# A change to a kernel

A Trainium2 kernel in raw Bass. Each change is traced through the code before it is run; then its result is given, and at the end why.

## The inputs

From the reference program:

~~~python
D_MODEL = 2048
BATCH = 1
SEQ = 256
DEPTH = 1
DEC_BATCH = 8
DEC_SEQ = 4
PAST_LEN = 256
PAGE_SIZE = 128
MIX_WIDTH = D_MODEL
A_WIDTH = MIX_WIDTH // 2
HEAD_DIM = 128
A_HEADS = A_WIDTH // HEAD_DIM
A_KV_HEADS = 2
IDX_HEADS = 16
IDX_DIM = 64
TOPK_MAX = 256
ATT_BLOCK = 128
NUM_BUCKETS = 32
MAX_DISTANCE = 128
B_WIDTH = MIX_WIDTH // 4
B_HEADS = 4
B_DV = B_WIDTH // B_HEADS
B_DK = B_DV // 2
GATE_RANK = 16
GATE_TEMP = 16.0
GLA_CHUNK = 64
C_WIDTH = MIX_WIDTH - A_WIDTH - B_WIDTH
C_GROUPS = 4
C_GROUP_DIM = C_WIDTH // C_GROUPS
GMLP_CHUNK = 128
FF_DIM = ((8 * D_MODEL // 3 + 255) // 256) * 256
PLE_DIM = 256
EPS = 1e-6
PROJ_SIZES = (A_HEADS * HEAD_DIM, A_KV_HEADS * HEAD_DIM, A_KV_HEADS * HEAD_DIM,
              IDX_HEADS * IDX_DIM, IDX_DIM, IDX_HEADS,
              B_HEADS * B_DK, B_HEADS * B_DK, B_WIDTH, GATE_RANK, B_WIDTH,
              C_WIDTH, C_WIDTH)
PROJ_TOTAL = sum(PROJ_SIZES)
kernel_name = "hybrid_dsa_gla_gmlp_decode_step"
~~~

The reference program's inputs, by name, type and shape:

~~~text
x_prompt: float32 [1, 256, 2048]
x_sample: float32 [8, 4, 2048]
cache_k: float32 [1, 20, 128, 2, 128]
cache_v: float32 [1, 20, 128, 2, 128]
cache_idx_k: float32 [1, 20, 128, 64]
state_gla: float32 [1, 8, 4, 64, 128]
page_table: int32 [8, 2]
p_prompt: float32 [1, 1, 256, 256]
p_sample: float32 [1, 8, 4, 256]
g_mix: float32 [1, 2048]
w_in: float32 [1, 2048, 5216]
q_norm_g: float32 [1, 128]
k_norm_g: float32 [1, 128]
rel_bias: float32 [32, 8]
w_gate_b: float32 [1, 16, 256]
b_gate_b: float32 [1, 256]
g_out_b: float32 [1, 128]
g_v_c: float32 [1, 512]
w_spatial: float32 [1, 4, 128, 128]
b_spatial: float32 [1, 4, 128]
w_out: float32 [1, 2048, 2048]
g_ffn: float32 [1, 2048]
w_ffn_gate: float32 [1, 2048, 5632]
w_ffn_up: float32 [1, 2048, 5632]
w_ffn_down: float32 [1, 5632, 2048]
g_ple: float32 [1, 2048]
w_ple_gate: float32 [1, 2048, 2048]
w_ple_proj: float32 [1, 256, 2048]
~~~

## The kernel

This version passes the check below. Parts that the changes do not touch are left out, as marked.

~~~python
from contextlib import ExitStack, contextmanager
import numpy as np
import concourse.bass as bass
from concourse import mybir
F32 = mybir.dt.float32
F32R = mybir.dt.float32r
I32 = mybir.dt.int32
U32 = mybir.dt.uint32
ALU = mybir.AluOpType
ACT = mybir.ActivationFunctionType
AX = mybir.AxisListType
P = 128
D = 2048
KT = D // P
SEQ, NB, NS = 256, 8, 4
TS = NB * NS
T = SEQ + TS
HD, NH, NG = 128, 8, 2
# ... lines 19 to 23 left out
BH, BDK, BDV, RANK = 4, 64, 128, 16
FF, PLE = 5632, 256
EPS = 1e-6
GATE_TEMP = 16.0
NBUCKET, MAXDIST = 32, 128
ROW_Q, ROW_RB, ROW_UC, ROW_K, ROW_V, ROW_KI, ROW_KD, ROW_QI = 0, 8, 12, 16, 18, 20, 21, 22
ROW_QB, ROW_KB, ROW_VB, ROW_VC = 30, 32, 34, 38
# ... lines 31 to 37 left out
N_OUT = D // P
# ... lines 39 to 42 left out
NSLOT = 4
GK = KT + PLE // P
NEG, MARK, TOP, BIG = -3.0e38, float(np.float32(-3.39e38)), 3.0e38, 1.0e30
DMAX = PAST + NS - 1
NDIST = 388
# ... lines 48 to 51 left out
TIMETABLE = {
# ... lines 53 to 98 left out
    65: [("decayed", 0), ("level_s", 0)],
    66: [("gelu_v", 0), ("norm_sq", 5)],
    67: [("norm", 5), ("kd_nat", 0)],
    68: [("norm_sq", 6), ("state_p", 0)],
    69: [("norm", 6)],
    71: [("vn_nat", 0)],
# ... lines 105 to 119 stand in the diff
        out[name] = (rows, at, cols)
        at += cols
    return out, at
def constants():
    where, total = const_columns()
    c = np.zeros((P, total), np.float32)
    def put(name, a):
        rows, at, cols = where[name]
        c[:rows, at:at + cols] = np.asarray(a, np.float32).reshape(rows, cols)
    p = np.arange(P)
    put("ident", np.eye(P))
    s, t = p[:, None], p[None, :]
    put("lev", np.stack([(s // (2 * L) == t // (2 * L)) & (s % (2 * L) < L) & (t % (2 * L) >= L)
                         for L in LEVELS], 1))
    put("tril", s <= t)
    b, i = np.arange(TS) // NS, np.arange(TS) % NS
    same = b[:, None] == b[None, :]
    put("wsm", (s // NS == t // NS) & (s <= t))
    scan = np.ones((P, T))
    scan[:, 0] = 0
    scan[:, SEQ::NS] = 0
    put("scan", scan)
    z, e, j, tq = p // 64, p % 64 // 32, p % 32 // NS, p % NS
    put("e16", p[:, None] == (2 * j + e)[None, :])
    put("wbm", ((b[None, None, :] == 2 * np.arange(NB // 2)[None, :, None] + z[:, None, None])
                & (i[None, None, :] == tq[:, None, None])) * (ID ** -0.5 * IH ** -0.5))
    adm = same & (i[None, :] <= i[:, None])
    put("adm", np.tile(adm, (4, 1)))
    put("admneg", np.tile(np.where(adm, 0.0, NEG), (4, 1)))
    rb, rt, rh = np.arange(P) // 32, np.arange(P) % 32 // NH, np.arange(P) % NH
    pb, pi, own = p % TS // NS, p % NS, p // TS == p % TS // (2 * NS)
    put("ex", np.stack([own[:, None] & (pb[:, None] == (4 * x + rb)[None, :]) & (pi[:, None] == rt[None, :])
                        for x in range(2)], 1) * BIG)
    put("eb", (p[:, None] < 2 * TS) & (p[:, None] % TS == (rt * NH + rh)[None, :]))
    put("blk", (p % TS // NS)[:, None] == np.arange(NB)[None, :])
    dist = np.maximum(DMAX - np.arange(NDIST), 0)
    half = NBUCKET // 2
# ... lines 157 to 163 stand in the diff
        self.eng, self.sem, self.n = eng, sem, 0
    def __call__(self, ins):
        self.n += 1
        ins.then_inc(self.sem, 1)
        self.eng.wait_ge(self.sem, self.n)
    @contextmanager
    def each(self, i, count, per):
        base, k = self.n, [0]
        def link(ins):
            k[0] += 1
            ins.then_inc(self.sem, 1)
            self.eng.wait_ge(self.sem, i * per + (base + k[0]))
        yield link
        assert k[0] == per, (k[0], per)
        self.n = base + per * count
def build_layer(nc, a, o):
    es = ExitStack()
    with es:
        def sb(name, shape, dt=F32, ctx=es):
            return ctx.enter_context(nc.sbuf_tensor(name, shape, dt))
        sems = {}
        def S(name):
            if name not in sems:
                sems[name] = es.enter_context(nc.semaphore(name))
            return sems[name]
        RW = 9 * P
        raw = sb("w_raw", [P, NSLOT, RW])
        whi = sb("w_hi", [P, NSLOT, RW], F32R)
        wlo = sb("w_lo", [P, NSLOT, RW], F32R)
        ones = sb("ones", [P, P])
        ones_r = sb("ones_r", [P, P], F32R)
# ... lines 195 to 205 left out
        tmp1, tmp2, tmp3 = tmp[:, 0, :], tmp[:, 1, :], tmp[:, 2, :]
        epsc = sb("epsc", [P, 1])
        epsw = sb("epsw", [P, 1])
        x_hi = sb("x_hi", [P, KT, T], F32R)
        x_lo = sb("x_lo", [P, KT, T], F32R)
# ... lines 211 to 214 left out
        proj = sb("proj", [P, N_ROWS, T], ctx=proj_ctx)
        def beneath(name, shape):
            with ExitStack() as own:
                return sb(name, shape, F32R, ctx=own)
        choice_r = beneath("choice_r", [P, 3 * P])
        where, n_const = const_columns()
        consts = sb("consts", [P, n_const], ctx=proj_ctx)
        C = {n: consts[0:r, at:at + cols] for n, (r, at, cols) in where.items()}
        bias_p = sb("bias_p", [P, NH, SEQ], ctx=proj_ctx)
        bias_r = beneath("bias_r", [P, T])
        bias_s = sb("bias_s", [P, T], ctx=proj_ctx)
        bias_n = sb("bias_n", [2 * TS, NS], ctx=proj_ctx)
        vnat = sb("vnat", [P, 3, NG * HD], ctx=proj_ctx)
        wi_n = sb("wi_n", [P, 2, IH], ctx=proj_ctx)
        sc = sb("sc", [P, 2, SEQ], ctx=proj_ctx)
        top8 = sb("top8", [P, 8], ctx=proj_ctx)
        chosen_s = beneath("chosen_s", [P, T])
        sc_s = sb("sc_s", [P, T + 7], ctx=proj_ctx)
# ... lines 233 to 244 stand in the diff
        ix_ctx = ExitStack()
        rl = [sb(f"rl{tt}", [P, 4, P * (tt + 1)], ctx=ix_ctx) for tt in range(2)]
        rl_s = sb("rl_s", [P, NB // 2, T], ctx=ix_ctx)
# ... lines 248 to 254 stand in the diff
        soft_s = sb("soft_s", [P, T + 3 * P], ctx=proj_ctx)
        proj_ctx.close()
        x_f = proj[:, 0:KT, :]
        SQ = ROW_QI + 3
        qk = proj[:, ROW_QI:ROW_QI + 8, :].rearrange("p (z n r) t -> p z n r t", z=2, n=2)
# ... lines 260 to 270 left out
        def rows(first, last):
            return proj[:, first:last, :].rearrange("p a t -> p (a t)")
# ... lines 273 to 275 left out
        s0 = [rows(r, r + 4)[:, 0:8 * BDV].rearrange("p (b r v) -> p b r v", b=4, r=2) for r in (ROW_K, ROW_VC)]
        sqb = tmp[:, 0:2, :]
        kdT = bc[:, :, :]
        ob = dd[:, :, :, :].rearrange("p a r t -> p (a r) t")
        osq = lg2[:, :, :]
# ... lines 281 to 296 left out
        p_hi = m_hi[:, 2:4, :]
        p_lo = m_lo[:, 0:2, :]
        acc = es.enter_context(nc.psum_tensor("acc", [P, 2, 512], F32))
        px = es.enter_context(nc.psum_tensor("px", [P, 6, 512], F32))
# ... lines 301 to 307 left out
        stream, tile0, g0, n_tiles = {}, {}, 0, 0
        for name, n, parts, src, first in phases:
# ... lines 310 to 315 left out
        def chunk(name, i, c):
            g0, n, parts, src, first = stream[name]
# ... lines 318 to 325 left out
        def exists(name, i, c):
            g0, n, parts, src, first = stream[name]
            return name in following or not isinstance(i, int) or i * 2 * len(parts) + c < n * len(parts)
        def load_chunk(sp, name, i, c):
            G, slot, row, k0, kt, nth, src = chunk(name, i, c)
            at = k0 % (src.shape[2] // P)
            merged = src is a["w_in"] and row == MISC_TILE
            if not isinstance(G, int) or G >= NSLOT:
                sp.wait_ge(S("w_lo_done"), G - (NSLOT - 1))
            if merged:
                dst = raw[:, slot, 0:kt * P].rearrange("p (k n) -> p k n", n=P)
                low, high = [src[r, :, at * P:(at + kt) * P].rearrange("p (k n) -> p k n", n=P) for r in (MISC_TILE, KI_TILE)]
                sp.dma_start(dst[:, :, 0:ID], low[:, :, 0:ID]).then_inc(S(f"misc_loaded{slot}"), 16)
                sp.dma_start(dst[:, :, ID:P], high[:, :, ID:P]).then_inc(loaded[slot], 16)
# ... lines 340 to 342 left out
        def load_phase(sp, name):
            g0, n, parts, src, first = stream[name]
# ... lines 345 to 347 left out
        def split_hi(act, name, i, c):
# ... lines 349 to 352 left out
            if not isinstance(G, int) or G >= NSLOT:
                act.wait_ge(S("w_used"), G - (NSLOT - 1))
            nc.scalar.activation(whi[:, slot, 0:kt * P], raw[:, slot, 0:kt * P], ACT.Copy).then_inc(S("w_hi_done"), 1)
        def split_lo(dve, name, i, c):
            G, slot, row, k0, kt, nth, src = chunk(name, i, c)
            dve.wait_ge(S("w_hi_done"), G + 1)
            nc.vector.tensor_tensor(wlo[:, slot, 0:kt * P], raw[:, slot, 0:kt * P], whi[:, slot, 0:kt * P].bitcast(F32),
                                    ALU.subtract).then_inc(S("w_lo_done"), 1)
# ... lines 361 to 367 left out
        def tile_done(name, i, j):
            g0, n, parts, src, first = stream[name]
            return i * (2 * len(parts)) + (g0 + (j + 1) * len(parts))
# ... lines 371 to 378 left out
        def paced(eng, name, split, evict, start=0):
            rounds_ = stream[name][1] // 2
            with eng.Fori(start, rounds_ - 1) as i:
                paced_round(eng, name, split, evict, i)
            paced_round(eng, name, split, evict, rounds_ - 1)
        def row_of(ap, k):
            return ap[k] if isinstance(ap, list) else ap[:, k, :]
        def products(out, slot, k0, kt, m_hi_, m_lo_, first=True, last=True, at=0):
            for k in range(kt):
                w_h = whi[:, slot, (at + k) * P:(at + k + 1) * P]
                w_l = wlo[:, slot, (at + k) * P:(at + k + 1) * P]
                nc.tensor.matmul(out, w_h, row_of(m_hi_, k0 + k), start=first and k == 0, stop=False)
                nc.tensor.matmul(out, w_h, row_of(m_lo_, k0 + k), start=False, stop=False)
                ins = nc.tensor.matmul(out, w_l, row_of(m_hi_, k0 + k), start=False, stop=last and k == kt - 1)
            return ins
# ... lines 394 to 403 left out
        def norm_sums(n):
            bank = 0 if n < 5 else 2
            return px[:, bank:bank + 2, :].rearrange("p b t -> p (b t)")
        levels = [P] + LEVELS
        def index_bank(tt):
# ... lines 409 to 414 stand in the diff
        def blocks(ap, n):
            L, w = levels[n], (T if levels[n] <= NS // 2 else SEQ)
            v = ap[:, :, 0:w].rearrange("p r (b l) -> p r b l", l=2 * L)
            return v[:, :, :, 0:L], v[:, :, :, L:2 * L], w // (2 * L), L
        @block.sync
        def _(sp):
            for k0, k1, parts in BEGIN:
                sp.dma_start(x_f[:, k0:k1, :], a["xT"][:, k0:k1, :]).then_inc(S(f"x_loaded{k0}"), 16)
                for t, c in parts:
                    sp.dma_start(quarter(raw, t, c), a["w_in"][SOURCE[t], :, 4 * c * P:4 * (c + 1) * P])\
                        .then_inc(loaded[2 * (c // 2) + t] if c % 2 else S(f"w_quarter{t}{c}"), 16)
            sp.dma_start(small[:, 0:9], a["small"]).then_inc(S("small_loaded"), 16)
# ... lines 427 to 433 stand in the diff
                load_chunk(sp, "in", c // NSLOT, c % NSLOT)
                if c == 3 * NSLOT + 1:
                    sp.wait_ge(S("acc_read"), kept(ROW_KI))
                    sp.dma_start(proj[0:ID, ROW_KD, :], proj[ID:P, ROW_KI, :]).then_inc(S("ki_copied"), 16)
            load_phase(sp, "out")
            for hf in range(HALVES):
                load_phase(sp, f"up{hf}")
                if hf == 0:
                    sp.dma_start(p_f[:, :, :], a["pT"]).then_inc(S("p_loaded"), 16)
                load_phase(sp, f"down{hf}")
            load_phase(sp, "ple")
            for m0, m1 in ((0, 8), (8, 12), (12, 14), (14, 15)):
                sp.wait_ge(S("y_ready"), m1)
                sp.dma_start(o["yT"][:, m0:m1, :], h[:, m0:m1, :]).then_inc(S("y_stored"), 16)
            for c, done, n in ((0, S("y_first"), 1), (T // 2, S("y_ready"), N_OUT)):
                sp.wait_ge(done, n)
                sp.dma_start(o["yT"][:, N_OUT - 1, c:c + T // 2], h[:, N_OUT - 1, c:c + T // 2]).then_inc(S("y_stored"), 16)
            sp.wait_ge(S("y_stored"), 16 * 6)
        @block.gpsimd
        def _(pool):
            link = Steps(pool, S("pool_step"))
            nc.gpsimd.memset(epsc[:, :], EPS)
            nc.gpsimd.memset(ones[:, :], 1.0).then_inc(S("ones_ready"), 1)
# ... lines 457 to 462 stand in the diff
            nc.gpsimd.dma_start(pages[:, :], a["pages"]).then_inc(S("pages_loaded"), 16)
            pool.wait_ge(S("pages_loaded"), 16)
            def page(b, n):
                return pool.value_load(pages[0:1, b * NPG + n:b * NPG + n + 1], min_val=0, max_val=NPOOL - 1)
            pool.wait_ge(S("x_ready"), KT)
# ... lines 468 to 472 left out
            def read_bias(dst, first, rows_, keys):
                src = bass.AP(tensor=table.tensor, offset=first, ap=[[NDIST - 1, rows_], [NCOPY * NDIST, NH], [1, keys]])
# ... lines 475 to 497 left out
            pool.wait_ge(S("att_zero"), 1)
# ... lines 499 to 522 left out
            def distances(n):
# ... lines 524 to 529 left out
                nc.gpsimd.tensor_tensor(d2, b2, mid, ALU.subtract).then_inc(S("d_level"), 1)
# ... lines 531 to 547 left out
            pool.dma_start(s0[0], a["state"][:, 0:4, :, :]).then_inc(S("s0_loaded"), 16)
# ... lines 549 to 552 left out
            pool.dma_start(s0[1], a["state"][:, 4:8, :, :]).then_inc(S("s0_loaded"), 16)
            pool.wait_ge(S("kdn_ready"), 1)
            pool.wait_ge(S("level_s_read"), 1)
            nc.gpsimd.tensor_tensor(kdm, kdn_s.unsqueeze(1).broadcast_to([P, NB, BDK]),
                                    C["blk"].unsqueeze(2).broadcast_to([P, NB, BDK]), ALU.mult).then_inc(S("kdm_ready"), 1)
# ... lines 558 to 560 left out
            pool.dma_start(o["gla_s"][:, 0:4, :, :], s0[0]).then_inc(S("state_stored"), 16)
# ... lines 562 to 567 left out
            pool.dma_start(o["gla_s"][:, 4:8, :, :], s0[1]).then_inc(S("state_stored"), 16)
            for nth, name in enumerate(["out", f"down{HALVES - 1}"]):
                pool.wait_ge(S("ms_mm"), nth + 1)
                link(nc.gpsimd.memset(ssq[:, :], 0.0))
                with pool.Fori(0, KT) as m, link.each(m, KT, 1) as lk:
# ... lines 573 to 576 left out
                    pool.wait_ge(S("ssq_added"), m + (nth * KT + 1))
        @block.scalar
        def _(act):
            link = Steps(act, S("act_step"))
# ... lines 581 to 585 left out
            def keep_raw(t):
                act.wait_ge(S("w_used"), 6 if t == 2 else 3 + t)
# ... lines 588 to 592 left out
            for k0, k1, parts in BEGIN:
# ... lines 594 to 596 left out
                for t, c in parts:
                    act.wait_ge(loaded[2 * (c // 2) + t] if c % 2 else S(f"w_quarter{t}{c}"), 16)
                    done, _ = quarter_hi(t, c)
                    A(quarter(whi, t, c), quarter(raw, t, c), ACT.Copy).then_inc(done, 4 if (t, c) == (1, 3) else 1)
            split_hi(act, "in", 1, 0)
            split_hi(act, "in", 1, 1)
            for c in range(2):
                A(proj[:, SQ + 8 * c:SQ + 8 * c + 8, :], x_f[:, 8 * c:8 * c + 8, :], ACT.Square).then_inc(S("x_sq"), 1)
# ... lines 605 to 612 left out
            act.wait_ge(S("consts_loaded"), 32)
# ... lines 614 to 616 left out
            def bias_out(_):
                act.wait_ge(S("btab_ready"), 1)
                act.dma_start(table, btab[:, :].unsqueeze(1).broadcast_to([NH, NCOPY, NDIST])).then_inc(S("table_written"), 16)
            def index(q):
                act.wait_ge(S("idx_mm"), q + 1)
                for tt in range(2):
                    if q:
                        act.wait_ge(S("rl_free"), 2 * q - 1 + tt)
                    bank = index_bank(tt)
# ... lines 626 to 630 left out
            def norm_sq(n):
# ... lines 632 to 638 left out
                A(sqb.rearrange("p a t -> p (a t)"), pair, ACT.Square).then_inc(S("norm_sq"), 1)
# ... lines 640 to 693 left out
            def gelu_u(r):
# ... lines 695 to 727 left out
                A(past[:, :, :].rearrange("p a v -> p (a v)"), px[:, 4, :], ACT.Copy).then_inc(S("past_ready"), 1)
            def outputs(_):
                act.wait_ge(S("o_mm"), 1)
                act.wait_ge(S("gsum_ready"), 1)
                A(ob[:, :, 0:SEQ], px[:, 0:4, 0:SEQ], ACT.Copy)
                for r in range(2):
# ... lines 734 to 739 stand in the diff
                A(sp_o[:, :, :].rearrange("p a b -> p (a b)"), px[:, 5, 0:256], ACT.Copy).then_inc(S("state_p_ready"), 1)
            def first_rows(_):
                act.wait_ge(S("mix_s_out"), 2)
                act.wait_ge(S("o_mm"), 1)
                A(m0_hi, proj[:, 0:M0, :], ACT.Copy).then_inc(S("m_hi_ready"), 1)
            def out_norm(_):
                act.wait_ge(S("o_ssq"), 1)
                link(A(osq, px[:, 0:4, 0:T], ACT.Ln, scale=1.0 / BDV, bias=epsc[:, 0:1]))
                A(osq, osq, ACT.Exp, scale=-0.5).then_inc(S("o_root"), 1)
# ... lines 749 to 751 left out
            stages = dict(bias_out=bias_out, index=index, index_s=index_s, norm_sq=norm_sq, norm=norm, values=values, exps=exps,
# ... lines 753 to 755 left out
                          out_norm=out_norm, store_kv=store_kv, gelu_u=gelu_u, past=past_read, first_rows=first_rows)
            for half in range(FIRST_STAGE, 2 * N_IN):
                do(stages, half)
                if half < 2 * N_IN - 1:
                    split_hi(act, "in", 0, half + NSLOT)
# ... lines 761 to 763 left out
            act.wait_ge(S("w_used"), 2 * N_IN)
            part(1)
            split_hi(act, "in", 0, 2 * N_IN - 1 + NSLOT)
            gelu_u(3)
# ... lines 768 to 780 left out
            for hf in range(HALVES):
                def gate(i, j):
                    if j == 0:
                        act.wait_ge(S("acc_read"), i * 2 + (tile0[f"up{hf}"] + 1))
                        nc.scalar.activation(tmp2, tmp1, ACT.Silu).then_inc(S("gate_ready"), 1)
# ... lines 786 to 790 left out
            nc.scalar.activation(p_hi, p_f[:, :, :], ACT.Copy).then_inc(S("p_hi_ready"), 1)
            def sigmoid(i, j):
                act.wait_ge(S("acc_read"), i * 2 + (tile0["ple"] + j + 1))
                nc.scalar.activation(tmp2, tmp1, ACT.Sigmoid).then_inc(S("ple_gate"), 1)
# ... lines 795 to 797 left out
        def _(dve):
            link = Steps(dve, S("dve_step"))
            V = nc.vector
            for k0, k1, parts in BEGIN:
                for k in range(k0, k1):
                    dve.wait_ge(S("x_hi_ready"), k + 1)
                    V.scalar_tensor_tensor(x_lo[:, k, :], x_f[:, k, :], gains[:, 0, k:k + 1],
                                           x_hi[:, k, :].bitcast(F32), ALU.mult, ALU.subtract).then_inc(S("x_ready"), 1)
                for t, c in parts:
                    dve.wait_ge(*quarter_hi(t, c))
                    done, _ = quarter_lo(t, c)
                    V.tensor_tensor(quarter(wlo, t, c), quarter(raw, t, c), quarter(whi, t, c).bitcast(F32), ALU.subtract)\
                        .then_inc(done, 1)
# ... lines 811 to 815 left out
            def keep(t):
                dve.wait_ge(S("w_used"), 2 * t + 2)
                V.tensor_tensor(proj[:, ORDER[t], :], acc[:, (t + 1) % 2, 0:T], rstd[:, :], ALU.mult).then_inc(S("acc_read"), 1)
# ... lines 819 to 840 left out
            def weights(_):
# ... lines 842 to 844 left out
                V.tensor_tensor(wb[:, :, :], px[:, 3, 64:64 + TS].unsqueeze(1).broadcast_to([P, NB // 2, TS]),
                                C["wbm"].rearrange("p (b t) -> p b t", b=NB // 2), ALU.mult).then_inc(S("weights_done"), 1)
# ... lines 847 to 855 left out
            def bias_table(_):
                dve.wait_ge(S("btab_mm"), 1)
                V.tensor_copy(btab[:, :], px[0:NH, 2, 0:NDIST]).then_inc(S("btab_ready"), 1)
# ... lines 859 to 892 left out
            def pick_s(arg):
                r0, r1 = arg
                if r0 == 0:
                    dve.wait_ge(S("att_zero"), 1)
# ... lines 897 to 943 left out
            def scale_q(_):
                V.tensor_scalar(qb, qb, BDK ** -0.5, None, ALU.mult).then_inc(S("qb_scaled"), 1)
# ... lines 946 to 952 left out
            def level(v):
                dve.wait_ge(S("level_mm"), v + 1)
                if v == 0:
                    dve.wait_ge(S("att_zero"), 1)
                for m in VISITS[v]:
                    bank = level_bank(m)
# ... lines 959 to 961 left out
                    else:
                        mask = C["ident"] if m == 0 else C["lev"][:, (m - 2) * P:(m - 1) * P]
                        V.copy_predicated(att[:, :, :, :], mask.bitcast(U32).unsqueeze(1).unsqueeze(1).broadcast_to([P, 2, 4, P]),
                                          px[:, bank:bank + 2, :].rearrange("p e (a t) -> p e a t", a=4)).then_inc(S("level_read"), 1)
                        dve.wait_ge(S("level_read"), m + 1)
                for m in (() if v == 4 else (2 * v, 2 * v + 1)):
# ... lines 968 to 971 left out
                    V.tensor_tensor(blocks(ke[:, m % 2], m)[0], k1, e1, ALU.mult).then_inc(S("level_ready"), 1)
# ... lines 973 to 982 left out
            def last(_):
# ... lines 984 to 987 left out
                V.tensor_tensor(by_seq(dd[:, 1, :, SEQ:T]), bs, bs[:, :, :, NS - 1:NS].broadcast_to([P, 2, NB, NS]),
                                ALU.subtract).then_inc(S("d_last"), 1)
            def decayed(_):
                dve.wait_ge(S("e_last"), 1)
                link(V.memset(qes[:, :, :, :], 0.0))
                for e in range(2):
                    pp = slice(64 * e, 64 * e + 64)
                    V.tensor_tensor(qes[pp, :, :, NS * e:NS * e + NS], by_seq(proj[pp, ROW_QB:ROW_QB + 2, SEQ:T]), by_seq(ebs[pp, :, :]),
                                    ALU.mult)
                V.tensor_tensor(kdT, kb, dd[:, 1, :, :], ALU.mult).then_inc(S("kd_ready"), 1)
            def keys_s(_):
                dve.wait_ge(S("table_written"), 16)
                link(V.memset(qpad[:, :, :, :], 0.0))
                for g in range(NG):
                    for b in range(NB):
                        V.tensor_copy(qpad[:, b, g, :].rearrange("p (t h) -> p t h", h=NH)[:, :, NR * g:NR * g + NR],
# ... lines 1004 to 1009 left out
            def softmax_s(x):
# ... lines 1011 to 1013 left out
                link(V.reciprocal(sm[:, 18:19], sm[:, 17:18]))
                V.tensor_scalar(prob_s, prob_s, sm[:, 18:19], None, ALU.mult).then_inc(S("p_s_ready"), 1)
            def mix_s_back(x):
                dve.wait_ge(S("mix_s_mm"), x + 1)
                for g in range(NG):
                    back = px[:, 3 * x, 256 + P * g:256 + P * g + P].rearrange("p (t h) -> p h t", h=NH)
# ... lines 1020 to 1022 left out
            def first_rows(_):
                dve.wait_ge(S("m_hi_ready"), 1)
                V.tensor_tensor(m0_lo, proj[:, 0:M0, :], m0_hi.bitcast(F32), ALU.subtract).then_inc(S("m_ready"), 1)
            def outputs(_):
                ends = by_seq(ebs[:, :, :])[:, :, :, NS - 1].rearrange("p r b -> p b r")
                dve.wait_ge(S("o_mm"), 1)
                for half in range(2):
# ... lines 1030 to 1036 stand in the diff
                dve.wait_ge(S("silu_ready"), 1)
                V.tensor_tensor(proj[:, ROW_RB:ROW_RB + 4, :], ob, proj[:, ROW_RB:ROW_RB + 4, :], ALU.mult)\
                    .then_inc(S("gla_ready"), 1)
            def state_s(half):
                dve.wait_ge(S("ss_mm"), half + 1)
                dve.wait_ge(S("s0_decayed"), 1)
                bank = 0 if half else 4
                new = px[:, bank:bank + 2, :].rearrange("p r (b v) -> p b r v", b=4)
                V.tensor_tensor(s0[half], s0[half], new, ALU.add)\
                    .then_inc(S("state_s_ready"), 1)
            def spatial(_):
# ... lines 1048 to 1055 left out
                dve.wait_ge(S("gsum_ready"), 1)
            def gelu_u(r):
                dve.wait_ge(S("gelu_ready"), r + 1)
                V.tensor_tensor(proj[:, ROW_UC + r, :], gsum[:, r, :], proj[:, ROW_UC + r, :], ALU.mult)\
                    .then_inc(S("gmlp_ready"), 1)
            stages = dict(weights=weights, bias_table=bias_table, index=index, index_end=index_end, pick=pick, pick_s=pick_s, norm_sq=norm_sq, norm=norm,
# ... lines 1062 to 1068 stand in the diff
                do(stages, half)
                if half < 2 * N_IN - 1:
                    split_lo(dve, "in", 0, half + NSLOT)
            for c in range(1, len(M_PARTS)):
                cs = slice(*M_PARTS[c])
                dve.wait_ge(S("m_hi_ready"), c + 1)
                V.tensor_tensor(m_lo[:, cs, :], proj[:, cs, :], m_hi[:, cs, :].bitcast(F32), ALU.subtract)\
                    .then_inc(S("m_ready"), 1)
                if c == 1:
                    split_lo(dve, "in", 0, 2 * N_IN - 1 + NSLOT)
                    gelu_u(3)
            def one(ap, m):
                return ap[:, bass.ds(m, 1), :].rearrange("p o t -> p (o t)")
            def tile_into_h(m, bank, chunks, tile, gain, lk):
                dve.wait_ge(S("w_used"), chunks)
                hm = one(h, m)
                V.tensor_tensor(hm, hm, acc[:, bank, 0:T], ALU.add).then_inc(S("acc_read"), 1)
# ... lines 1086 to 1088 left out
                lk(V.tensor_scalar(tmp1, hm, gains[:, gain, bass.ds(m, 1)], None, ALU.mult))
                lk(V.tensor_copy(one(n_hi, m), tmp1))
                V.tensor_tensor(one(n_lo, m), tmp1, one(n_hi, m).bitcast(F32), ALU.subtract)\
                    .then_inc(S("n_ready"), 1)
            def rounds(name, evict_tile, per):
                n_rounds = stream[name][1] // 2
                with dve.Fori(0, n_rounds - 1) as i, link.each(i, n_rounds - 1, per) as lk:
                    paced_round(dve, name, split_lo, lambda i, j: evict_tile(i, j, lk), i)
                paced_round(dve, name, split_lo, lambda i, j: evict_tile(i, j, link), n_rounds - 1)
            t0 = tile0["out"]
            def into_h(i, j, lk):
                dve.wait_ge(S("h_loaded"), 32)
                dve.wait_ge(S("state_stored"), 16 * 3)
                tile_into_h(i * 2 + j, j, tile_done("out", i, j), i * 2 + (t0 + j + 1), 1, lk)
            rounds("out", into_h, 4)
            for hf in range(HALVES):
                ut = tile0[f"up{hf}"]
                def hidden(i, j, lk):
                    dve.wait_ge(S("w_used"), tile_done(f"up{hf}", i, j))
                    dve.wait_ge(S("root_ready"), 2)
                    if j == 0:
                        V.tensor_tensor(tmp1, acc[:, 0, 0:T], rstd[:, :], ALU.mult).then_inc(S("acc_read"), 1)
                        return
                    V.tensor_tensor(tmp3, acc[:, 1, 0:T], rstd[:, :], ALU.mult).then_inc(S("acc_read"), 1)
                    dve.wait_ge(S("acc_read"), i * 2 + (ut + 2))
                    dve.wait_ge(S("gate_ready"), i + (hf * FH + 1))
                    lk(V.tensor_tensor(tmp3, tmp3, tmp2, ALU.mult))
                    lk(V.tensor_copy(one(a_hi, i), tmp3))
                    V.tensor_tensor(one(a_lo, i), tmp3, one(a_hi, i).bitcast(F32), ALU.subtract)\
# ... lines 1118 to 1121 left out
                def more_h(i, j, lk):
                    tile_into_h(i * 2 + j, j, tile_done(name, i, j), i * 2 + (dt + j + 1), gain, lk)
                rounds(name, more_h, 0 if gain is None else 4)
            dve.wait_ge(S("p_hi_ready"), 1)
            V.tensor_tensor(p_lo, p_f[:, :, :], p_hi.bitcast(F32), ALU.subtract).then_inc(S("p_ready2"), 1)
            def ple(i, j, lk):
                dve.wait_ge(S("gate_mm"), i * 2 + (j + 1))
# ... lines 1129 to 1142 stand in the diff
            rounds("ple", ple, 2)
        @block.tensor
        def _(pe):
            M = nc.tensor.matmul
            tr = nc.tensor.transpose
            ident = C["ident"]
            def group(name, i, j, out, hi_, lo_, ready=lambda k: None, after=lambda q: None, between=None):
                n_parts = len(stream[name][2])
                for q in range(n_parts):
# ... lines 1152 to 1154 left out
                    at = 0
                    if between and q == 0:
                        at = kt // 2
                        products(out, slot, k0, at, hi_, lo_, last=False)
                        between()
                    products(out, slot, k0 + at, kt - at, hi_, lo_, first=q == 0 and not at, last=q == n_parts - 1, at=at)\
                        .then_inc(S("w_used"), 1)
                    after(q)
            def tile_free(name, i, per, j):
                if isinstance(i, int) and tile0[name] + per * i + j < 2:
                    return
                pe.wait_ge(S("acc_read"), i * per + (tile0[name] + j - 1))
            def mean_squares(n):
                M(px[:, 5, 0:T], ones[:, :], ssq[:, :], start=True, stop=True).then_inc(S("ms_mm"), 1)
            firsts = [(0, 0, 0, 2), (0, 0, 2, 4), (1, 0, 0, 4)] + [(t, c, 4 * c, 4 * c + 4) for c in range(1, 4) for t in range(2)]
            for t, c, k0, k1 in firsts:
# ... lines 1171 to 1181 left out
                if c % 2:
                    ins.then_inc(S("w_used"), 1)
# ... lines 1184 to 1189 left out
            def weights(_):
                pe.wait_ge(S("acc_read"), kept(ROW_KI))
                pe.wait_ge(S("consts_loaded"), 32)
# ... lines 1193 to 1196 left out
            def bias_table(_):
                M(px[0:NH, 2, 0:NDIST], relb[:, :], C["bucket"], start=True, stop=True).then_inc(S("btab_mm"), 1)
            def index(q):
# ... lines 1200 to 1203 left out
                for tt in range(2):
                    nk, bank = P * (tt + 1), index_bank(tt)
                    for jj in range(2):
                        for e in range(2):
                            pp = slice(64 * e, 64 * e + 64)
# ... lines 1209 to 1218 left out
            def index_s(_):
# ... lines 1220 to 1222 left out
                for b in range(NB):
                    for e in range(2):
                        at = 64 * (b % 2) + 32 * e
# ... lines 1226 to 1248 left out
            def softmax(u):
# ... lines 1250 to 1256 left out
                for r0 in range(0, NR, per):
                    bank = px[:, 2 + r0 * nk // 512, :]
# ... lines 1259 to 1272 left out
            def mix(u):
                tt, g = UNITS[u]
                pe.wait_ge(S("pt_ready"), u + 1)
                for s in range(tt + 1):
                    ins = M(px[:, 2, :], vnat[:, s, g * HD:(g + 1) * HD], pt[:, NR * P * s:NR * P * (s + 1)],
                            start=s == 0, stop=s == tt)
                ins.then_inc(S("mix_mm"), 1)
            def gate(_):
                pe.wait_ge(S("wgb_loaded"), 16)
                pe.wait_ge(S("norm_root"), 1)
                for r in range(2):
                    ins = M(px[:, r, 0:T], wgb[:, r * P:(r + 1) * P], proj[:, ROW_KI, :], start=True, stop=True)
# ... lines 1285 to 1289 left out
            def level(v):
# ... lines 1291 to 1298 left out
                if v == 0:
                    pe.wait_ge(S("mix_s_out"), 1)
                    pe.wait_ge(S("exp_s_ready"), 2)
                    pe.wait_ge(S("qb_scaled"), 1)
                    pe.wait_ge(S("acc_read"), kept(ROW_KB + 1))
# ... lines 1304 to 1315 stand in the diff
                for n, m in enumerate((0, 7, 8)):
                    q_, k_ = pairs(m)
                    for r in range(2):
                        for e in range(2):
                            pp, at = slice(64 * e, 64 * e + 64), TS * (2 * r + e)
                            ins = M(px[at:at + TS, e, TS * n:TS * n + TS], k_[pp, r, SEQ:T], q_[pp, r, SEQ:T],
                                    start=True, stop=True)
                ins.then_inc(S("level_s_mm"), 1)
            def vn_nat(_):
# ... lines 1325 to 1329 left out
                for g in range(4):
                    ins = M(px[TS * g:TS * g + TS, 4, 0:P], proj[:, ROW_VC + g, SEQ:T], ident, start=True, stop=True)
                ins.then_inc(S("vn_mm"), 1)
            def vb_nat(_):
# ... lines 1334 to 1340 left out
                for q in range(BH):
                    ins = M(px[TS * q:TS * q + TS, 4, 0:BDV], proj[:, ROW_VB + q, SEQ:T], ident, start=True, stop=True)
# ... lines 1343 to 1365 left out
            def mix_s(x):
                pe.wait_ge(S("pt_s_ready"), x + 1)
                pe.wait_ge(S("v_pages"), 16 * 4 * NPG * (x + 1))
                for s, w in enumerate(widths):
                    for b4 in range(4):
                        at = P * s + 32 * b4
# ... lines 1372 to 1389 left out
            def outputs(_):
                pe.wait_ge(S("gsum_ready"), 1)
                pe.wait_ge(S("past_ready"), 1)
                for r in range(2):
                    for e in range(2):
# ... lines 1395 to 1397 left out
                        M(px[:, hd, P:SEQ], vbn[:, 0, vs], att_c[:, e, r, :], start=True, stop=False)
                        M(px[:, hd, P:SEQ], vbn[:, 1, vs], att[:, e, 2 + r, :], start=False, stop=True)
                    M(out_s(r), vbn_s, att_s[:, 2 * TS * r:2 * TS * r + 2 * TS].rearrange("p (e b i) -> p b e i", e=2, b=NB),
                      start=r == 0, stop=False)
                    for half in range(2):
                        ins = M(out_s(r)[:, 4 * half:4 * half + 4, :, :], past[:, 2 * half + r, :],
# ... lines 1404 to 1406 left out
            def past_mm(_):
# ... lines 1408 to 1410 left out
                for half in range(2):
                    for r in range(2):
                        place = P * (2 * half + r)
                        for b in range(4):
                            ins = M(px[32 * b:32 * b + 32, 4, place:place + P], qes[:, r, 4 * half + b, :],
                                    s0[half][:, b, r, :], start=True, stop=True)
                ins.then_inc(S("past_mm"), 1)
            def state_p(_):
                pe.wait_ge(S("kdn_ready"), 1)
                for r in range(2):
                    for e in range(2):
                        hd = 2 * r + e
                        for tt in range(2):
                            ins = M(px[64 * e:64 * e + 64, 5, P * r:P * r + P], kdn[:, tt, 64 * hd:64 * hd + 64],
# ... lines 1425 to 1433 stand in the diff
                pe.wait_ge(S("o_root") if half else S("state_p_ready"), 1)
                bank = 0 if half else 4
                for b in range(4):
                    for r in range(2):
                        for e in range(2):
                            own = slice(TS * (2 * r + e), TS * (2 * r + e) + TS)
                            ins = M(px[64 * e:64 * e + 64, bank + r, BDV * b:BDV * b + BDV], kdm[own, 4 * half + b, :], vbn_s[own, :],
                                    start=True, stop=True)
                ins.then_inc(S("ss_mm"), 1)
            def spatial(_):
# ... lines 1444 to 1447 left out
                for g in range(4):
                    cs = slice(P * g, P * g + P)
                    for tt in range(2):
                        M(px[:, g, P * tt:P * tt + P], vnn[:, tt, cs], ws[:, g, :], start=True, stop=True)
                M(px[:, 5, 0:4 * TS], vnn_s, wss, start=True, stop=True).then_inc(S("sp_gm"), 1)
            stages = dict(weights=weights, bias_table=bias_table, index=index, index_s=index_s, index_end=index_end,
# ... lines 1454 to 1456 left out
                          out_norm=out_norm, state_s=state_s, spatial=spatial, past=past_mm, mix_s_back=mix_s_back)
            for t in range(NSLOT, N_IN):
                if t == NSLOT:
# ... lines 1460 to 1464 left out
            for c, (a0, a1) in enumerate(M_PARTS):
                pe.wait_ge(S("m_ready"), c + 1)
                for j in range(2):
# ... lines 1468 to 1470 left out
                    ins = products(acc[:, j, 0:T], (2 * N_IN + 2 * j + a0 // 8) % NSLOT, a0, a1 - a0, out_hi, out_lo, first=c == 0, last=a1 == KT,
                                   at=a0 % 8)
                    if (a1, j) in ((8, 0), (16, 1)):
                        ins.then_inc(S("w_used"), 1)
                    if (a1, j) == (16, 0):
                        ins.then_inc(S("w_used"), 2)
# ... lines 1477 to 1480 left out
            def behind_norm(name, n, hi_, lo_):
                g0, _, parts, *_ = stream[name]
                tile_free(name, 0, 2, 0)
                pe.wait_ge(S("w_lo_done"), g0 + 1)
                pe.wait_ge(S("n_ready"), n * KT - 1)
                products(acc[:, 0, 0:T], g0 % NSLOT, 0, parts[0], hi_, lo_, last=False).then_inc(S("w_used"), 1)
                pe.wait_ge(S("w_lo_done"), g0 + 2)
                rest = KT - parts[0]
                products(acc[:, 0, 0:T], (g0 + 1) % NSLOT, parts[0], rest - 1, hi_, lo_, first=False, last=False)
                pe.wait_ge(S("n_ready"), n * KT)
                ins = products(acc[:, 0, 0:T], (g0 + 1) % NSLOT, KT - 1, 1, hi_, lo_, first=False, at=rest - 1)
                ins.then_inc(S("w_used") if name != "ple" else S("gate_mm"), 1)
                pe.wait_ge(S("ssq_added"), n * KT)
                mean_squares(n)
            for hf in range(HALVES):
# ... lines 1496 to 1499 left out
                with pe.Fori(1 if hf == 0 else 0, FH) as i:
# ... lines 1501 to 1505 left out
                for j in range(2):
                    tile_free(f"down{hf}", 0, 2, j)
                    group(f"down{hf}", 0, j, acc[:, j, 0:T], a_hi, a_lo, ready=hidden_ready)
                with pe.Fori(1, N_OUT // 2) as i:
                    for j in range(2):
# ... lines 1511 to 1535 stand in the diff
    k, m = w.shape
    return np.ascontiguousarray(w.reshape(kt, P, m // P, P).transpose(2, 1, 0, 3).reshape(m // P, P, kt * P))
def kernel(**inputs):
    import concourse.bacc as bacc
    from concourse.bass_utils import run_bass_kernel_spmd
    x = {k: np.asarray(v) for k, v in inputs.items()}
    def featT(p, s, n):
        both = np.concatenate([p.reshape(SEQ, n * P), s.reshape(TS, n * P)])
        return np.ascontiguousarray(both.T.reshape(n, P, T).transpose(1, 0, 2))
    w = x["w_in"][0]
    edges = np.cumsum([0, NH * HD, NG * HD, NG * HD, IH * ID, ID, IH, BH * BDK, BH * BDK, BH * BDV, RANK,
                       BH * BDV, 4 * P, 4 * P])
    q, k, v, qi, ki, wi, qb, kb, vb, gb, rb, uc, vc = [w[:, s:e] for s, e in zip(edges, edges[1:])]
    misc = np.zeros((D, P), w.dtype)
    misc[:, 0:IH] = wi
    misc[:, GB0:GB0 + RANK] = gb
    w_in = np.concatenate([qi, ki, ki, misc, q, k, v, qb, kb, vb, vc, rb, uc], axis=1)
    gate, up = tiles(x["w_ffn_gate"][0], KT), tiles(x["w_ffn_up"][0], KT)
    down = x["w_ffn_down"][0].reshape(HALVES, 2, DK, P, N_OUT, P).transpose(0, 4, 1, 3, 2, 5)
    small = np.concatenate([x["q_norm_g"][0][:, None], x["k_norm_g"][0][:, None], x["g_out_b"][0][:, None],
                            x["b_gate_b"][0].reshape(2, P).T, x["g_v_c"][0].reshape(4, P).T], axis=1)
    w_sp = x["w_spatial"][0].transpose(2, 0, 1)
    arrays = {
        "xT": featT(x["x_prompt"], x["x_sample"], KT),
        "pT": featT(x["p_prompt"], x["p_sample"], PLE // P),
        "gains": np.stack([x[g][0].reshape(KT, P).T for g in ("g_mix", "g_ffn", "g_ple")], axis=1),
# ... lines 1562 to 1570 left out
        "cache_ik": np.tile(x["cache_idx_k"][0].transpose(0, 2, 1), (1, 2, 1)),
# ... lines 1572 to 1575 left out
        "w_sps": np.tile(w_sp[0:NS, :, 0:NS], (NB, 1, NB)),
# ... lines 1577 to 1598 left out
~~~

## The check

Each version is built for the chip and then run in the instruction-level simulator with its race detector on. The run must end, and the outputs must be finite and agree with the reference within bounds. A version can fail by a data race, a semaphore race, a deadlock, NaN or inf, wrong values, a read of memory that it has not written, or a refusal by the build. The simulator fills memory that was never written with NaN and refuses most reads of bytes that still belong to an earlier tile.

## Change 1, to the kernel above

~~~diff
--- before.py
+++ after.py
@@ -105,15 +105,15 @@
     72: [("spatial", 0)],
     73: [("past", 0)],
     74: [("gate_rows", 0), ("outputs", 0)],
-    76: [("out_norm", 0), ("gelu_u", 0)],
-    77: [("state_s", 0)],
+    76: [("gelu_u", 0)],
+    77: [("out_norm", 0), ("state_s", 0)],
     78: [("gelu_u", 1)],
-    79: [("state_s", 1), ("first_rows", 0)],
-    80: [("gelu_u", 2)],
+    79: [("out_scale", 0), ("first_rows", 0)],
+    80: [("state_s", 1), ("gelu_u", 2)],
 }
 CONST = {"ex": (P, 2 * P), "eb": (P, P), "ident": (P, P), "lev": (P, 7 * P), "tril": (P, P), "wsm": (P, P),
          "scan": (P, T), "e16": (P, P), "wbm": (P, NB // 2 * TS), "adm": (P, TS), "admneg": (P, TS),
-         "blk": (P, NB), "bucket": (NBUCKET, NDIST)}
+         "blk": (P, NB), "bucket": (P, NDIST)}
 def const_columns():
     at, out = 0, {}
     for name, (rows, cols) in CONST.items():
@@ -157,7 +157,7 @@
     large = half + (np.log(np.maximum(dist, 1).astype(np.float32) / half)
                     / np.float32(np.log(MAXDIST / half)) * (NBUCKET - half)).astype(np.int32)
     bucket = np.where(dist < half, dist, np.minimum(large, NBUCKET - 1))
-    put("bucket", np.arange(NBUCKET)[:, None] == bucket[None, :])
+    put("bucket", p[:, None] == bucket[None, :])
     return c
 class Steps:
     def __init__(self, eng, sem):
@@ -233,12 +233,14 @@
         top8s = sb("top8s", [P, 8], ctx=proj_ctx)
         sm = sb("sm", [P, 20], ctx=proj_ctx)
         wgb = sb("wgb", [P, 256], ctx=proj_ctx)
+        osq_lo = beneath("osq_lo", [P, 4, T])
         lg2 = sb("lg2", [P, 4, T], ctx=proj_ctx)
         la, lsp = lg2[:, 0:2, :], lg2[:, 2:4, :]
         bc = sb("bc", [P, 2, T], ctx=proj_ctx)
         dd = sb("dd", [P, 2, 2, T], ctx=proj_ctx)
         ebs = sb("ebs", [P, 2, TS], ctx=proj_ctx)
         qes = sb("qes", [P, 2, NB, 32], ctx=proj_ctx)
+        osq_hi = beneath("osq_hi", [P, 4, T])
         att = sb("att", [P, 2, 4, P], ctx=proj_ctx)
         att_c = sb("att_c", [P, 2, 2, P], ctx=proj_ctx)
         att_s = sb("att_s", [P, BH * TS], ctx=proj_ctx)
@@ -248,7 +250,7 @@
         wb = sb("wb", [P, NB // 2, TS], ctx=ix_ctx)
         qi_s = sb("qi_s", [P, NB, 32], ctx=ix_ctx)
         btab = sb("btab", [NH, NDIST], ctx=ix_ctx)
-        relb = sb("relb", [NBUCKET, NH], ctx=ix_ctx)
+        relb = sb("relb", [P, NH], ctx=ix_ctx)
         ix_ctx.close()
         soft = sb("soft", [P, 2 * NR * SEQ + NB * NG * 32], ctx=proj_ctx)
         sp_o = sb("sp_o", [P, 2, BDV], ctx=proj_ctx)
@@ -409,6 +411,7 @@
             return 0 if tt else 4
         def level_bank(m):
             return 4 if m and m % 2 == 0 else 0
+        PARTS = {1: [(0, P, 0)], 2: [(0, 64, 64)], 3: [(0, 64, 0), (64, P, 64)]}
         VISITS = [(0,), (1, 2), (3, 4), (5, 6), (7, 8)]
         def by_seq(ap):
             return ap.rearrange("p r (b i) -> p r b i", i=NS)
@@ -427,7 +430,8 @@
             for c in range(NSLOT):
                 load_chunk(sp, "in", 1, c)
             sp.dma_start(consts[:, :], a["consts"]).then_inc(S("consts_loaded"), 16)
-            sp.dma_start(relb[:, :], a["rel_bias"]).then_inc(S("consts_loaded"), 16)
+            sp.wait_ge(S("att_zero"), 1)
+            sp.dma_start(relb[0:NBUCKET, :], a["rel_bias"]).then_inc(S("consts_loaded"), 16)
             sp.wait_ge(S("att_zero"), 1)
             sp.dma_start(wgb[GB0:GB0 + RANK, :], a["w_gate_b"]).then_inc(S("wgb_loaded"), 16)
             for c in range(2 * NSLOT, 2 * N_IN):
@@ -457,6 +461,7 @@
             nc.gpsimd.memset(att[:, :, :, :], 0.0)
             nc.gpsimd.memset(att_s[:, :], 0.0)
             nc.gpsimd.memset(wgb[:, :], 0.0)
+            nc.gpsimd.memset(relb[:, :], 0.0)
             nc.gpsimd.memset(vnat[:, 2, :], 0.0)
             nc.gpsimd.memset(bias_s[:, :], 0.0)
             nc.gpsimd.memset(sc_s[:, T:T + 7], TOP).then_inc(S("att_zero"), 1)
@@ -734,6 +739,7 @@
                     ins = A(ob[:, 2 * r:2 * r + 2, SEQ:T].rearrange("p e (b i) -> p e b i", b=NB),
                             out_s(r).rearrange("p b e i -> p e b i"), ACT.Copy)
                 link(ins)
+                A(osq_hi[:, :, :], ob, ACT.Square)
                 A(osq, ob, ACT.Square).then_inc(S("osq_ready"), 1)
             def state_p(_):
                 act.wait_ge(S("sp_mm"), 1)
@@ -1030,7 +1036,9 @@
                     ins = V.tensor_tensor(s0[half], s0[half], ends[:, 4 * half:4 * half + 4, :].unsqueeze(3)
                                           .broadcast_to([P, 4, 2, BDV]), ALU.mult)
                 ins.then_inc(S("s0_decayed"), 1)
-            def out_norm(_):
+                dve.wait_ge(S("osq_ready"), 1)
+                V.tensor_tensor(osq_lo[:, :, :], osq, osq_hi[:, :, :].bitcast(F32), ALU.subtract).then_inc(S("osq_split"), 1)
+            def out_scale(_):
                 dve.wait_ge(S("o_root"), 1)
                 link(V.scalar_tensor_tensor(ob.rearrange("p a t -> p (a t)"), ob.rearrange("p a t -> p (a t)"),
                                             small[:, 2:3], osq.rearrange("p a t -> p (a t)"), ALU.mult, ALU.mult))
@@ -1062,7 +1070,7 @@
                           softmax=softmax, exps=exps, gate=gate, scan=scan, level=level, level_s=level_s, last=last,
                           decayed=decayed, keys_s=keys_s, softmax_s=softmax_s, mix_s_back=mix_s_back, outputs=outputs,
                           keys_i=keys_i, scale_q=scale_q, state_s=state_s, first_rows=first_rows,
-                          gelu_u=gelu_u, out_norm=out_norm, spatial=spatial)
+                          gelu_u=gelu_u, out_scale=out_scale, spatial=spatial)
             for half in range(FIRST_STAGE, 2 * N_IN):
                 if half % 2:
                     keep(half // 2)
@@ -1129,14 +1137,15 @@
                 dve.wait_ge(S("root_ready"), 3)
                 V.tensor_tensor(tmp1, acc[:, j, 0:T], rstd[:, :], ALU.mult).then_inc(S("acc_read"), 1)
                 dve.wait_ge(S("ple_gate"), i * 2 + (j + 1))
-                dve.wait_ge(S("w_used"), tile_done("ple", i, j))
                 hm = one(h, i * 2 + j)
                 if isinstance(i, int) and (i, j) == (N_OUT // 2 - 1, 1):
                     half = T // 2
-                    for c, done in ((0, S("y_first")), (half, S("y_ready"))):
-                        link(V.tensor_tensor(tmp3[:, c:c + half], tmp2[:, c:c + half], px[:, j, c:c + half], ALU.mult))
+                    for c, done, mm, count in ((0, S("y_first"), S("first_mm"), 1), (half, S("y_ready"), S("w_used"), tile_done("ple", i, j))):
+                        dve.wait_ge(mm, count)
+                        link(V.tensor_tensor(tmp3[:, c:c + half], tmp2[:, c:c + half], px[:, 2 if c else 1, c:c + half], ALU.mult))
                         V.tensor_tensor(hm[:, c:c + half], hm[:, c:c + half], tmp3[:, c:c + half], ALU.add).then_inc(done, 1)
                     return
+                dve.wait_ge(S("w_used"), tile_done("ple", i, j))
                 lk(V.tensor_tensor(tmp3, tmp2, px[:, j, 0:T], ALU.mult))
                 V.tensor_tensor(hm, hm, tmp3, ALU.add).then_inc(S("y_ready"), 1)
                 dve.wait_ge(S("y_ready"), i * 2 + (j + 1))
@@ -1304,12 +1313,13 @@
                 for m in VISITS[v]:
                     (q_, k_), bank = pairs(m), level_bank(m)
                     for tt in range(1 if m == 1 else 2):
-                        tq = 1 if m == 1 else tt
                         for r in range(2):
-                            for e in range(2):
-                                pp = slice(64 * e, 64 * e + 64)
-                                ins = M(px[:, bank + e, 256 * tt + P * r:256 * tt + P * r + P], k_[pp, r, P * tt:P * tt + P],
-                                        q_[pp, r, P * tq:P * tq + P], start=True, stop=True)
+                            for s0, s1, t0 in PARTS[min(m, 3) if m else 3]:
+                                for e in range(2):
+                                    pp, first, tq = slice(64 * e, 64 * e + 64), P * tt, P * (1 if m == 1 else tt)
+                                    at = 256 * tt + P * r + t0
+                                    ins = M(px[s0:s1, bank + e, at:at + s1 - s0], k_[pp, r, first + s0:first + s1],
+                                            q_[pp, r, tq + t0:tq + t0 + s1 - s0], start=True, stop=True)
                 ins.then_inc(S("level_mm"), 1)
             def level_s(_):
                 pe.wait_ge(S("level_read"), 9)
@@ -1425,9 +1435,10 @@
                                     vbn[:, tt, BDV * hd:BDV * hd + BDV], start=tt == 0, stop=tt == 1)
                 ins.then_inc(S("sp_mm"), 1)
             def out_norm(_):
-                pe.wait_ge(S("osq_ready"), 1)
+                pe.wait_ge(S("osq_split"), 1)
                 for q in range(BH):
-                    ins = M(px[:, q, 0:T], ones[:, :], osq[:, q, :], start=True, stop=True)
+                    M(px[:, q, 0:T], ones_r[:, :], osq_hi[:, q, :], start=True, stop=False)
+                    ins = M(px[:, q, 0:T], ones_r[:, :], osq_lo[:, q, :], start=False, stop=True)
                 ins.then_inc(S("o_ssq"), 1)
             def state_s(half):
                 pe.wait_ge(S("kdm_ready"), 1)
@@ -1511,25 +1522,34 @@
                         tile_free(f"down{hf}", i, 2, j)
                         group(f"down{hf}", i, j, acc[:, j, 0:T], a_hi, a_lo)
             g0, _, parts, *_ = stream["ple"]
-            def ple(i, j):
+            def ple(i, j, at_end=False):
                 tile_free("ple", i, 2, j)
                 pe.wait_ge(S("w_lo_done"), i * 4 + (g0 + 2 * j + 1))
                 products(acc[:, j, 0:T], (g0 + 2 * j) % NSLOT, 0, parts[0], n_hi, n_lo, last=False).then_inc(S("w_used"), 1)
                 pe.wait_ge(S("w_lo_done"), i * 4 + (g0 + 2 * j + 2))
                 products(acc[:, j, 0:T], (g0 + 2 * j + 1) % NSLOT, parts[0], KT - parts[0], n_hi, n_lo, first=False)\
                     .then_inc(S("gate_mm"), 1)
-                if not isinstance(i, int):
+                if not isinstance(i, int) or i:
                     pe.wait_ge(S("y_ready"), i * 2 + (j - 1))
-                inputs(j)
+                if at_end:
+                    last_inputs()
+                else:
+                    inputs(j)
             def inputs(j):
                 products(px[:, j, 0:T], (g0 + 2 * j + 1) % NSLOT, 0, GK - KT, p_hi, p_lo, at=KT - parts[0]).then_inc(S("w_used"), 1)
+            def last_inputs():
+                for bank, c0, c1, done in ((1, 0, T // 2, S("first_mm")), (2, T // 2, T, S("w_used"))):
+                    products(px[:, bank, c0:c1], (g0 + 3) % NSLOT, 0, GK - KT, p_hi[:, :, c0:c1], p_lo[:, :, c0:c1], at=KT - parts[0])\
+                        .then_inc(done, 1)
             behind_norm("ple", 2, n_hi, n_lo)
             pe.wait_ge(S("p_ready2"), 1)
             inputs(0)
             ple(0, 1)
-            with pe.Fori(1, N_OUT // 2) as i:
+            with pe.Fori(1, N_OUT // 2 - 1) as i:
                 for j in range(2):
                     ple(i, j)
+            for j in range(2):
+                ple(N_OUT // 2 - 1, j, at_end=j == 1)
 SHAPES = {"yT": (P, KT, T), "kvT": (P, 4, T), "kiT": (ID, T), "gla_p": (P, 2, BDV), "gla_s": (P, NB, 2, BDV),
           "vn_s": (P, 4, TS)}
 def tiles(w, kt):
~~~

### Trace

1. The hunks, in order.
 - Timetable: `out_norm` goes from 76 to 77, ahead of `state_s(0)`. `out_scale` is new at 79, ahead of `first_rows`. `state_s(1)` goes from 79 to 80.
 - `bucket` constant: rows 32 to 128, same 388 columns, filled from `p`.
 - `osq_lo`, `osq_hi`: F32R `[P, 4, T]`, placed beneath `lg2` and beneath `att`.
 - `relb`: 128 rows, zeroed by Pool; its DMA goes to rows 0:32 behind `att_zero`.
 - `PARTS`: smaller level matmuls, px banks 0, 1, 4, 5.
 - ACT `outputs`: one more Square. DVE `outputs`: subtraction and `osq_split`. DVE `out_norm` is renamed `out_scale`.
 - PE `out_norm`: two F32R matmuls per bank 0 to 3.
 - Last gating tile: halves in px banks 1 and 2, new semaphore `first_mm`, last PE round peeled.

2. Is `relb` fully written before its matmul? `memset(relb[:, :], 0.0)` precedes the Pool memset that increments `att_zero`. SP executes `sp.wait_ge(S("att_zero"), 1)` and then fills `relb[0:NBUCKET, :]`. Both DMAs raise `consts_loaded`, and the printed waits ask for 32, their full total, so neither can stand in for the other. PE `weights` waits for 32 and stands before `bias_table` in the stages. Rows 32 to 127 are zero, and `p == bucket` is false there since bucket is at most 31. The K=128 product equals the old K=32 product. The `consts` width is unchanged, so no space moves. SP already waited for `att_zero` on its next line, and those Pool memsets stand before its `x_ready` wait, so no cycle is added in the printed lines.

3. Level matmuls: do the masks ask only for written columns? The list is `PARTS[min(m, 3) if m else 3]`.
 - m=0: two 64-blocks on the diagonal; the mask is `ident`, inside them.
 - m=1: the full 128 x 128 product with tq = P and only tt=0, as before.
 - m=2 (L=64): s in 0:64, t in 64:128. The mask for L=64 is exactly s<64, t>=64.
 - m=3..8 (L<=32): s and t share a 2L block, which lies inside one 64 half, so both are covered.
 Middle trip, m=5, tt=1, r=1, second part: output partitions 64:128, columns 256+128+64=448 to 511, keys 192:256, queries 192:256. This agrees with the old address of those elements.

4. `copy_predicated` still streams the entire bank pair. Unwritten quarters hold stale PSUM contents, but the predicate does not select them, so they do not enter `att`. Each matmul is `start=True, stop=True` and no partial sum stays open, so clearing written-bits loses nothing. On row tiles, the Trainium skill's PSUM page warns of two row tiles in one bank. Here e=0 (rows 0:64) always writes `bank` and e=1 (rows 64:128) `bank+1`. The two column halves of one bank come from the same row tile. The local name `s0` hides the outer state views inside `level` only; `state_s` and `past_mm` keep theirs.

5. Where do the new square buffers lie? `beneath` allocates at the stack position and releases it. `osq_lo` therefore has the bytes of `lg2`, that is, of `osq`. `osq_hi` is 4*288*4 = 4608 bytes: all 4096 bytes of `att` and the first 512 of `att_c`.
 Could ACT overwrite `att` while PE reads it? ACT `outputs` starts with `act.wait_ge(S("o_mm"), 1)`. The PE `outputs` matmuls read `att` and `att_c`, and complete in program order; the name and waits put `o_mm` at their end, though its increment line is left out. No printed later stage reads `att`.

6. The split itself. ACT waits for its `ob` copies through `link(ins)`, writes `osq_hi`, then `osq` with `osq_ready`. ACT is a strict FIFO, and the increment sits on the second write. DVE waits for `osq_ready` and forms `osq - osq_hi` into `osq_lo`, which coincides element for element with its first input. That is an exact in-place operation, with no shifted overlap. The result is the rounding remainder, in F32R. PE waits for `osq_split`, so both operands are ready.
 For each q, the first matmul starts bank q and the second accumulates in the same bank. `ones_r` is an F32R buffer that existed already; its writer is in left-out lines. The sum is hi + lo, with the same `1.0 / BDV` scale following. Both matmul operands are F32R, 288 columns, inside one bank.
 ACT `out_norm` then overwrites `osq`, which is also `osq_lo`, after `o_ssq` on the last matmul. That closes the write-after-read.

7. Does the new schedule cycle? DVE at 74 waits for ACT's `osq_ready`, which needs `o_mm` and `gsum_ready`; DVE gave `gsum_ready` at 72. At 77 PE does `out_norm`, then `state_s(0)`; ACT produces `o_root`; DVE `state_s(0)` needs `ss_mm` 1 from PE. At 79 DVE needs `o_root`, already produced at 77. At 80 PE `state_s(1)` needs `o_root`, and DVE needs `ss_mm` 2. No edge points backwards. Banks 0 to 3 were copied out by ACT before `osq_ready`; banks 0, 1 are reused by `state_s(1)` only after `o_root`, after ACT's Ln has read them.

8. Does `first_rows` now precede something it overwrites? DVE `first_rows` used to follow `state_s(1)`, hence `ss_mm` 2; now `m0_lo` is written earlier than those matmuls may read `kdm` and `vbn_s`. The placement of `m0_lo` is in left-out lines. For `m0_hi`, ACT waited only for `mix_s_out` and `o_mm` before too, and ACT `out_norm` at 77 has awaited `o_ssq`. So even an overlap of `m0_hi` with `osq_hi` would be ordered. DVE `out_scale` still precedes DVE `first_rows`. No printed line shows a conflict; `m0_lo` stays a residual risk.

9. Last round of the gate. PE runs round 0 statically, Fori 1..6, then i=7. For i=7, j=0 the wait is `y_ready` >= 13, and bank 0 was last read for tile 12. For j=1 it is 14, covering tile 13 in bank 1. The new condition `or i` keeps this wait for static 7 and omits it for static 0. Slots come from g0+2j modulo 4, and a round is four chunks, so static and looped slots agree.

10. `last_inputs` writes bank 1 columns 0:144 with `first_mm`, then bank 2 columns 144:288 with `w_used`. DVE waits for `first_mm` 1 and reads `px[:, 1, 0:144]`, then waits for `w_used` at `tile_done("ple", 7, 1)` = 28+g0+4 and reads `px[:, 2, 144:288]`. Only one `w_used` increment is made for that input chunk, so the total is unchanged. DVE reading bank 1 during PE's writes to bank 2 touches different banks. Bank 2's last printed reader was ACT `out_norm`, before `o_root`, for which PE waited.
 Each half starts its own bank at k=0 and finishes six matmuls. `p_hi[:, :, c0:c1]` keeps k as dim 1, as `row_of` needs. `y_ready` still reaches 16, and `y_first` still covers the first half.

11. Weighing. The riskiest printed access is `osq_hi` over `att` and part of `att_c`; `act.wait_ge(S("o_mm"), 1)` closes it, and `osq_split` and `o_ssq` close its later life. The bank split agrees in bank, columns and counts. What remains is the unseen placement of `m0_lo` and other late overlays: a possible data race, not a shown one. The forecast is a pass.

Verdict before the run: it passes the check (chance of passing: 80 in 100).

### Result

The version passed the check. It also gave the right result on a Trainium2 chip.

## Why change 1 passed

A near version failed with a data race:

~~~text
PsumBankConflict: PSUM bank conflict (core 0): DVE READ(px) and the earlier PE WRITE(px) both use PSUM bank 3, partitions 0-31, and nothing orders them: the earlier instruction is PE instruction #10396 and engine DVE is only synchronized with PE instructions through #10390.
Prior Instruction I-8109 :  PE Matmult out=[dt.float32@px_set+656:[[3072, 128], [1, 144]]] in=[dt.float32r@x_hi_set+1008:[[4608, 128], [1, 144]], dt.float32r@w_lo_set+2176:[[4608, 128], [1, 128]]] start_tensor_calc=False stop_tensor_calc=True tile_size=(128, 128) tile_position=(0, 0)  update:S[w_used]++1
[cut]
~~~

From that version to this one:

~~~diff
--- before.py
+++ after.py
@@ -1143,5 +1143,5 @@
                     for c, done, mm, count in ((0, S("y_first"), S("first_mm"), 1), (half, S("y_ready"), S("w_used"), tile_done("ple", i, j))):
                         dve.wait_ge(mm, count)
-                        link(V.tensor_tensor(tmp3[:, c:c + half], tmp2[:, c:c + half], px[:, j, c:c + half], ALU.mult))
+                        link(V.tensor_tensor(tmp3[:, c:c + half], tmp2[:, c:c + half], px[:, 2 if c else 1, c:c + half], ALU.mult))
                         V.tensor_tensor(hm[:, c:c + half], hm[:, c:c + half], tmp3[:, c:c + half], ALU.add).then_inc(done, 1)
                     return
@@ -1539,6 +1539,6 @@
                 products(px[:, j, 0:T], (g0 + 2 * j + 1) % NSLOT, 0, GK - KT, p_hi, p_lo, at=KT - parts[0]).then_inc(S("w_used"), 1)
             def last_inputs():
-                for c0, c1, done in ((0, T // 2, S("first_mm")), (T // 2, T, S("w_used"))):
-                    products(px[:, 1, c0:c1], (g0 + 3) % NSLOT, 0, GK - KT, p_hi[:, :, c0:c1], p_lo[:, :, c0:c1], at=KT - parts[0])\
+                for bank, c0, c1, done in ((1, 0, T // 2, S("first_mm")), (2, T // 2, T, S("w_used"))):
+                    products(px[:, bank, c0:c1], (g0 + 3) % NSLOT, 0, GK - KT, p_hi[:, :, c0:c1], p_lo[:, :, c0:c1], at=KT - parts[0])\
                         .then_inc(done, 1)
             behind_norm("ple", 2, n_hi, n_lo)
~~~

The easiest place to break was the last gating tile. PE now signals after half of it, so DVE multiplies that half while PE still writes the other.

What keeps it right is `(1, 0, T // 2, S("first_mm")), (2, T // 2, T, S("w_used"))`, together with DVE's `px[:, 2 if c else 1, c:c + half]`. The halves lie in two PSUM banks, and each read waits for the semaphore on its own half's last matmul.

The near version kept both halves in `px[:, 1, ...]`. Its message names a PE write at offset 656 = 512 + 144, 144 columns wide, with `update:S[w_used]++1`: the last matmul of the second half, #10396. DVE was ordered only through #10390. Each half takes 2 × 3 = 6 matmuls, so #10390 is the one carrying `first_mm`. The DVE instruction is cut off; it is likely the first-half multiply.

The deciding rule comes from the Trainium skill's PSUM page and agrees with the message: two engines may not access one bank and 32-partition quadrant at once, even at disjoint columns. Bank 2 is free by then: `state_s(1)` on PE waited for `o_root`, which follows ACT's read of banks 0 to 3.

The trace in hindsight. The forecast was right. Step 10 decided it: it gave the halves banks 1 and 2, matched `first_mm` and `w_used` to the reads, and counted six matmuls per half, which the near message confirms.



Step 11 ranked `osq_hi` over `att` as riskiest; the one failure shown lies in the bank split that step 10 closed.

Step 2 took the order of `weights` before `bias_table` from the stages, but the timetable lines for them are left out. Step 5 placed `o_mm` without its increment line, and step 8 left `m0_lo` open because its placement is not printed. The pass, under the race detector and with right values, settles these for this version in the simulator; the chip run adds a right result there.

To carry over. When a change lets VectorE read part of a PSUM result while TensorE still writes the rest, check that the parts lie in different banks (or quadrants), since disjoint columns are not enough, and that each read waits for its own part's last matmul.
